# Forward pass of attention, gated FFN, SSD, Hyena and MLP blocks

A Trainium2 kernel in Tile, and a series of changes to it. Each change is traced through the code, then its result is given.

The kernel streams weights through `Stream`: each unit arrives by DMA in a `raw` tile, the scalar engine rounds halves into `hi`, and the vector engine writes the remainders into `lo`. The tensor engine multiplies these by activations split the same way and accumulates in `mm` PSUM tiles. Epilogues such as `qk` and `up_ev` are Python generators, and `tick` resumes each of them once, in list order, for every four weight tiles, so their instructions are interleaved with the matmuls in a fixed written order. Temporary tiles share a small number of slots per tag, while long-lived arrays such as `x`, `qrot` and `kn` are single buffers. Flags read by `until` and the `pend` sets read by `need` decide when a generator or a matmul may be written after the data it uses.

## The inputs

The reference program's inputs, by name, type and shape:

~~~text
x: float32 [1, 256, 2048]
norm1_g: float32 [2, 2048]
w_in: float32 [2, 2048, 3584]
q_norm_g: float32 [2, 128]
k_norm_g: float32 [2, 128]
sink: float32 [2, 8]
sgu_ln_g: float32 [2, 1024]
sgu_ln_b: float32 [2, 1024]
w_s: float32 [2, 8, 128, 128]
b_s: float32 [2, 8, 128]
attn_out_g: float32 [2, 1024]
sgu_out_g: float32 [2, 1024]
w_o: float32 [2, 2048, 2048]
norm2_g: float32 [2, 2048]
w_up: float32 [2, 2048, 11264]
conv_w: float32 [2, 3, 11264]
conv_b: float32 [2, 11264]
w_down: float32 [2, 5632, 2048]
c_2: float32 [1, 2048]
ctx_2: float32 [1, 256, 2048]
c_ctx_2: float32 [2048]
w_ada_2: float32 [1, 2048, 12288]
b_ada_2: float32 [1, 12288]
norm1_w_2: float32 [1, 2048]
w_in_2: float32 [1, 2048, 5664]
hy_conv_w_2: float32 [1, 3, 3072]
hy_conv_b_2: float32 [1, 3072]
filt_w1_2: float32 [1, 33, 64]
filt_b1_2: float32 [1, 64]
filt_freq_2: float32 [1, 64]
filt_w2_2: float32 [1, 64, 64]
filt_b2_2: float32 [1, 64]
filt_w3_2: float32 [1, 64, 4096]
hy_bias_2: float32 [1, 2, 1024]
hy_norm_w_2: float32 [1, 1024]
ssd_conv_w_2: float32 [1, 3, 1536]
ssd_conv_b_2: float32 [1, 1536]
dt_bias_2: float32 [1, 2, 16]
a_log_2: float32 [1, 2, 16]
ssd_d_2: float32 [1, 16]
ssd_norm_w_2: float32 [1, 1024]
w_out_2: float32 [1, 2048, 2048]
norm2_w_2: float32 [1, 2048]
w_mlp1_2: float32 [1, 2048, 8192]
w_mlp2_2: float32 [1, 8192, 2048]
final_norm_w_2: float32 [2048]
~~~

## The kernel

This version passes the check below. Parts that the changes do not touch are left out, as marked.

~~~python
import math
from contextlib import ExitStack
import numpy as np
import concourse.bass as bass
import concourse.tile as tile
from concourse import mybir
F32 = mybir.dt.float32
F32R = mybir.dt.float32r
ALU = mybir.AluOpType
AF = mybir.ActivationFunctionType
AX = mybir.AxisListType
PSUM = bass.MemoryType.PSUM
P = 128
T = 256
D = 2048
KT = D // P
NH = 8
FF_T = 44
EPS = 1e-6
UNIT = 16
HALF = 8
MAGIC = 12582912.0
TWO_PI = (6.28125, 0.0019350051879882812, 3.0199159819e-07)
PI_LO = 3.1415925
RAW_BUFS = 3
HI_BUFS = 5
LO_BUFS = 4
MM_BUFS = 5
WO_FIRST = 8
LEAD_IN = (4, 2)
LEAD_O = 3
LEAD_UP = 2
LEAD_DOWN = 2
DOWN_MERGED = True
ADA_UP = 0.17
ADA_DOWN = 0.5
FFN_PIECES = [(0, 15), (15, 30), (30, 44)]
def tiles(w, ks, ms):
    K, M = w.shape
    v = w.reshape(K // P, P, M // P, P)
    return v[ks, :, ms, :]
def order_a(m_list, k_list):
    ks = [k for m in m_list for k in k_list]
    ms = [m for m in m_list for k in k_list]
    return ks, ms
def order_b(m_list, k_list):
    ks = [k for k in k_list for m in m_list]
    ms = [m for k in k_list for m in m_list]
    return ks, ms
def order_m(m_list, k_list, first):
    a, b = order_b(m_list[:first], k_list)
    c, d = order_a(m_list[first:], k_list)
    return a + c, b + d
# ... lines 54 to 82 left out
def units_of(a, ks, ms):
    t = tiles(a, np.array(ks), np.array(ms))
    return t.reshape(-1, UNIT, P, P).transpose(0, 2, 1, 3).reshape(-1, P, UNIT * P)
def cols(v):
    v = np.asarray(v, np.float32).reshape(-1, P)
    return v.T
PV = {}
def _pv(name, n):
    PV[name] = (PV["_n"], n)
    PV["_n"] += n
# ... lines 93 to 125 left out
    def put(name, v):
        o, n = PV[name]
        pv[:, o:o + n] = cols(v)
# ... lines 129 to 164 left out
def constants():
# ... lines 166 to 171 left out
    s = np.sin(ang).T
    o["rope"] = np.concatenate([np.concatenate([c, c], 0), np.concatenate([s, -s], 0)], 1).astype(np.float32)
    i = np.arange(T)[:, None]
    j = np.arange(T)[None, :]
    m = np.where(np.abs(i - j) <= 128, 0.0, -1e30).astype(np.float32)
    o["mask"] = np.ascontiguousarray(m.reshape(2, P, T).transpose(1, 0, 2))
    o["ident"] = np.eye(P, dtype=np.float32)
    L = T
    w = 2 * np.pi * (np.arange(L) + 0.5) / (2 * L)
# ... lines 181 to 202 left out
def wait(n):
    for _ in range(n):
        yield
def late(n, g):
    yield from wait(n)
    yield from g
class Act:
    def __init__(self, t):
        self.t = t
        self.pend = set()
class Stream:
    def __init__(self, k, units):
        self.k = k
        self.units = units
        self.raw = {}
        self.his = {}
        self.dma_pos = 0
        self.hi_done = 0
        self.lo_done = 0
        self.cur = None
        self.cur_id = -1
        self.off = HALF
        self.halves = {}
        self.limit = 1 << 30
    def pump_dma(self, upto=1 << 30):
        nc = self.k.nc
        while self.dma_pos < min(self.units, self.lo_done // 2 + RAW_BUFS, upto):
            t = self.k.p_raw.tile([P, UNIT * P], F32, tag="raw", name="raw")
            w = self.k.i["wst"][self.dma_pos]
            if self.dma_pos == 0:
                h = HALF * P
                nc.sync.dma_start(out=t[:, :h], in_=w[:, :h])
                nc.sync.dma_start(out=t[:, h:], in_=w[:, h:])
            else:
                nc.sync.dma_start(out=t, in_=w)
            self.raw[self.dma_pos] = t
            self.dma_pos += 1
    def emit_hi(self):
        u, half = divmod(self.hi_done, 2)
        if u >= self.units:
            return False
        self.pump_dma()
        sl = self.raw[u][:, half * HALF * P:(half + 1) * HALF * P]
        hi = self.k.p_hi.tile([P, HALF, P], F32R, tag="hi", name="hi")
        self.k.nc.scalar.copy(out=hi.rearrange("p a b -> p (a b)"), in_=sl)
        self.his[self.hi_done] = (hi, sl)
        self.hi_done += 1
        return True
    def emit_lo(self):
        if self.lo_done >= 2 * self.units:
            return False
        u, half = divmod(self.lo_done, 2)
        hi, sl = self.his.pop(self.lo_done)
        lo = self.k.p_lo.tile([P, HALF, P], F32R, tag="lo", name="lo")
        self.k.nc.vector.tensor_tensor(
            out=lo.rearrange("p a b -> p (a b)"), in0=sl, in1=hi.rearrange("p a b -> p (a b)").bitcast(F32),
            op=ALU.subtract,
        )
        self.halves[self.lo_done] = (hi, lo)
        self.lo_done += 1
        if half == 1:
            self.raw.pop(u)
            self.pump_dma()
        return True
    def prefetch(self, cur):
        while self.hi_done < min(cur + HI_BUFS, self.limit):
            if not self.emit_hi():
                break
        while self.lo_done < min(cur + LO_BUFS, self.limit, self.hi_done):
            if not self.emit_lo():
                break
    def advance(self):
        self.halves.pop(self.cur_id, None)
        self.cur_id += 1
        self.prefetch(self.cur_id)
        self.cur = self.halves[self.cur_id]
        self.off = 0
    def tile(self, n=1):
        if self.off == HALF:
            self.advance()
        if self.off % 4 == 0:
            self.k.tick()
        o = self.off
        self.off += n
        hi, lo = self.cur
        return (
            hi[:, o:o + n].rearrange("p a b -> p (a b)"),
            lo[:, o:o + n].rearrange("p a b -> p (a b)"),
        )
class Prog:
    def __init__(self, tc, i, o, ctx):
        self.tc = tc
        self.nc = tc.nc
        self.i = i
        self.o = o
        self.ctx = ctx
        self.gens = []
        self.flags = set()
        self.rate = 0.0
    def pool(self, name, bufs=1, space=None, ctx=None):
        kw = {"space": space} if space is not None else {}
        return (ctx or self.ctx).enter_context(self.tc.tile_pool(name=name, bufs=bufs, **kw))
    def add(self, g):
        self.gens.append(g)
        return g
    def tick(self):
        for g in list(self.gens):
            try:
                next(g)
            except StopIteration:
                self.gens.remove(g)
    def drain(self, g=None):
        n = 0
        while self.gens if g is None else g in self.gens:
            self.tick()
            n += 1
            assert n < 10000
    def until(self, *names):
        while not all(n in self.flags for n in names):
            yield
    def need(self, act, k):
        n = 0
        while k in act.pend:
            self.tick()
            n += 1
            assert n < 10000, k
    def setup(self, units):
# ... lines 330 to 336 left out
        self.x = self.p_act.tile([P, KT, T], F32, name="x")
        self.u = [Act(self.p_act.tile([P, KT, 2, T], F32R, name=f"u{n}")) for n in range(2)]
        c = self.p_const
        self.pv = c.tile([P, PV["_n"]], F32, name="pv")
        self.ident = c.tile([P, P], F32, name="ident")
        self.ones = c.tile([P, P], F32, name="ones")
        self.eps = c.tile([P, 1], F32, name="eps")
        self.warm = c.tile([P, 1], F32, name="warm")
        self.acc = c.tile([P, T], F32, name="acc")
        self.vx = c.tile([P, T], F32, name="vx")
        self.rx = c.tile([P, T], F32, name="rx")
        self.vn = c.tile([P, 2], F32, name="vn")
        self.rn = c.tile([P, 2], F32, name="rn")
        self.mod = c.tile([P, 2, 96, 2], F32, name="mod")
        self.hdn = c.tile([64, T], F32, name="hdn")
        self.st = Stream(self, units)
    def col(self, name, j=0):
        o, n = PV[name]
        return self.pv[:, o + j:o + j + 1]
    def mmps(self):
        return self.p_mm.tile([P, 512], F32, tag="mm", name="mm")
    def aux(self):
        return self.p_aux.tile([P, 512], F32, tag="aux", name="aux")
    def mm3(self, d, hi, lo, act, k, first, last):
        nc = self.nc
        self.need(act, k)
        a = act.t[:, k]
        nc.tensor.matmul(d, lhsT=hi, rhs=a[:, 0], start=first, stop=False)
        nc.tensor.matmul(d, lhsT=hi, rhs=a[:, 1], start=False, stop=False)
        nc.tensor.matmul(d, lhsT=lo, rhs=a[:, 0], start=False, stop=last)
    def mm_a(self, ps, act, k, first, last, merged=False, dst=0):
        nc = self.nc
        hi, lo = self.st.tile()
        if merged:
            self.mm3(ps[:, dst * T:(dst + 1) * T], hi, lo, act, k, first, last)
            return
        self.need(act, k)
        a = act.t[:, k]
        nc.tensor.matmul(ps, lhsT=hi, rhs=a.rearrange("p a b -> p (a b)"), start=first, stop=False)
        nc.tensor.matmul(ps[:, T:2 * T], lhsT=lo, rhs=a[:, 0], start=False, stop=last)
    def mm_b(self, pss, act, k, n, first, last):
        nc = self.nc
        hi, lo = self.st.tile(n)
        self.need(act, k)
        for h in range(2):
            ps = pss[h][:, :n * P]
            ah = act.t[:, k, 0, h * P:(h + 1) * P]
            al = act.t[:, k, 1, h * P:(h + 1) * P]
            nc.tensor.matmul(ps, lhsT=ah, rhs=hi, start=first, stop=False)
            nc.tensor.matmul(ps, lhsT=ah, rhs=lo, start=False, stop=False)
            nc.tensor.matmul(ps, lhsT=al, rhs=hi, start=False, stop=last)
    def gemm_a(self, act, ks=range(KT), merged=False):
        return self.gemm_m(1, act, ks, merged)[0]
    def gemm_m(self, count, act, ks=range(KT), merged=False):
        pss = [self.mmps() for _ in range(count)]
        ks = list(ks)
        for n, k in enumerate(ks):
            for ps in pss:
                self.mm_a(ps, act, k, n == 0, n == len(ks) - 1, merged)
        return pss
    def put_hi(self, act, k, src, scale=None):
        nc = self.nc
        d = act.t[:, k, 0]
        if scale is None:
            nc.scalar.copy(out=d, in_=src)
        else:
            nc.scalar.activation(out=d, in_=src, func=AF.Copy, scale=scale)
    def put_lo(self, act, k, src, scale=None):
        nc = self.nc
        d = act.t[:, k]
        if scale is None:
            nc.vector.tensor_tensor(out=d[:, 1], in0=src, in1=d[:, 0].bitcast(F32), op=ALU.subtract)
        else:
            nc.vector.scalar_tensor_tensor(
                out=d[:, 1], in0=src, scalar=scale, in1=d[:, 0].bitcast(F32), op0=ALU.mult, op1=ALU.subtract
            )
        act.pend.discard(k)
    def sq(self, pool, src, first, acc):
        if first:
            self.nc.scalar.activation(out=acc, in_=src, func=AF.Square)
            return None
        s = pool.tile([P, T], F32, tag="sq", name="sq", bufs=2)
        self.nc.scalar.activation(out=s, in_=src, func=AF.Square)
        return s
    def sq_add(self, s, acc):
        if s is not None:
            self.nc.vector.tensor_tensor(out=acc, in0=acc, in1=s, op=ALU.add)
    def norm(self, name, r, acc, n, v=None, nat=None):
        nc = self.nc
        self.flags.discard(name)
        ps = self.aux()
        nc.tensor.matmul(ps[:, :T], lhsT=self.ones, rhs=acc, start=True, stop=True)
        w = T
        if nat is not None:
            for h in range(2):
                nc.tensor.matmul(
                    ps[:, T + h:T + h + 1], lhsT=acc[:, h * P:(h + 1) * P], rhs=self.ones[:, 0:1], start=True, stop=True
                )
        yield
        nc.scalar.activation(out=r, in_=ps[:, :T], func=AF.Sqrt, scale=1.0 / n, bias=self.eps)
        if nat is not None:
            rn, vn = nat
            nc.scalar.activation(out=rn, in_=ps[:, T:T + 2], func=AF.Sqrt, scale=1.0 / n, bias=self.eps)
            nc.vector.tensor_scalar(
                out=vn, in0=ps[:, T:T + 2], scalar1=1.0 / n, scalar2=EPS, op0=ALU.mult, op1=ALU.add
            )
        if v is not None:
            nc.vector.tensor_scalar(out=v, in0=ps[:, :T], scalar1=1.0 / n, scalar2=EPS, op0=ALU.mult, op1=ALU.add)
        yield
        nc.vector.reciprocal(out=r, in_=r)
        if nat is not None:
            nc.vector.reciprocal(out=rn, in_=rn)
        self.flags.add(name)
    def warm_sqrt(self):
        self.nc.scalar.activation(out=self.warm, in_=self.eps, func=AF.Sqrt)
    def load_x(self):
        nc = self.nc
        nc.gpsimd.memset(self.ones, 1.0)
        nc.gpsimd.memset(self.eps, EPS)
        o, n = PV["norm1_g0"]
        assert o == 0
        nc.scalar.dma_start(out=self.pv[:, 0:n], in_=self.i["pv"][:, 0:n])
        xq = lambda q: nc.sync.dma_start(out=self.x[:, 2 * q:2 * q + 2], in_=self.i["xT"][:, 2 * q:2 * q + 2])
        xq(0)
        self.st.pump_dma(1)
        for q in (1, 2):
            xq(q)
        self.st.pump_dma(2)
        for q in (3, 4, 5):
            xq(q)
        self.st.pump_dma(3)
        for q in (6, 7):
            xq(q)
        nc.scalar.dma_start(out=self.pv[:, n:], in_=self.i["pv"][:, n:])
        nc.scalar.dma_start(out=self.ident, in_=self.i["ident"])
        self.u[0].pend = set(range(KT))
        self.add(self.first_norm())
    def first_norm(self):
        nc = self.nc
        for k in range(KT):
            xk = self.x[:, k]
            g = self.col("norm1_g0", k)
            self.put_hi(self.u[0], k, xk, scale=g)
            self.put_lo(self.u[0], k, xk, scale=g)
            if k == 0:
                nc.scalar.activation(out=self.acc, in_=xk, func=AF.Square)
            else:
                s = (self.vx, self.rx)[k % 2]
                nc.scalar.activation(out=s, in_=xk, func=AF.Square)
                nc.vector.tensor_tensor(out=self.acc, in0=self.acc, in1=s, op=ALU.add)
            if k > 0:
                yield
        yield from wait(2)
        yield from self.norm("nx", self.rx, self.acc, D, v=self.vx, nat=(self.rn, self.vn))
    def mixer(self, l, ps0):
        nc = self.nc
        u0, u1 = self.u
        with ExitStack() as ctx:
            p = self.pool(f"mix{l}", ctx=ctx)
            rope = p.tile([P, 512], F32, name="rope")
            mask = p.tile([P, 2, T], F32, name="mask")
            sink = p.tile([P, NH], F32, name="sink")
            qb = p.tile([P, NH, P], F32, name="qb")
            wsT = p.tile([P, NH, P], F32, name="wsT")
            nc.sync.dma_start(out=rope, in_=self.i["rope"])
            nc.sync.dma_start(out=mask, in_=self.i["mask"])
            nc.sync.dma_start(out=sink, in_=self.i["sink"][:, l * NH:(l + 1) * NH])
            nc.sync.dma_start(out=qb, in_=self.i["bs"][l].rearrange("p (h q) -> p h q", h=NH))
            nc.sync.dma_start(out=wsT, in_=self.i["wsT"][l].rearrange("p (h q) -> p h q", h=NH))
            kg = p.tile([P, 512], F32, tag="pt", name="kg", bufs=1)
            qrot = p.tile([P, NH, T], F32, name="qrot")
            kn = p.tile([P, 2, T], F32, name="kn")
            v = p.tile([P, 2, T], F32, name="v")
            gv = p.tile([P, 2, NH * P], F32, name="gv")
            qs = p.tile([P, 2, NH], F32, name="qs")
            acca = p.tile([P, T], F32, name="acca")
            accs = p.tile([P, T], F32, name="accs")
            fl = lambda n: f"{n}.{l}"
            def tmp(tag, bufs=2):
                return p.tile([P, T], F32, tag=tag, name=tag, bufs=bufs)
            def qk(ps, h, is_q):
                c1 = tmp("c1")
                s = tmp("s", 3)
                nc.scalar.copy(out=c1, in_=ps[:, T:])
                yield
                nc.vector.tensor_tensor(out=s, in0=ps[:, :T], in1=c1, op=ALU.add)
                yield from wait(2)
                cg = rope if is_q else kg
                sq = tmp("sq")
                nc.scalar.activation(out=sq, in_=s, func=AF.Square)
                dst = qrot[:, h]
                t2 = tmp("t2")
                nc.vector.tensor_tensor(out=dst, in0=s, in1=cg[:, :T], op=ALU.mult)
                nc.vector.tensor_tensor(out=t2[0:64], in0=s[64:128], in1=cg[64:128, T:], op=ALU.mult)
                nc.vector.tensor_tensor(out=t2[64:128], in0=s[0:64], in1=cg[0:64, T:], op=ALU.mult)
                nc.vector.tensor_tensor(out=dst, in0=dst, in1=t2, op=ALU.add)
                yield from wait(2)
                a = self.aux()
                if is_q:
                    for b in range(2):
                        nc.tensor.matmul(
                            a[:, b:b + 1], lhsT=sq[:, b * P:(b + 1) * P], rhs=self.ones[:, 0:1], start=True, stop=True
                        )
                    yield
                    nc.vector.tensor_copy(out=qs[:, :, h], in_=a[:, 0:2])
                    self.flags.add(fl(f"q{h}"))
                    return
                nc.tensor.matmul(a[:, :T], lhsT=self.ones, rhs=sq, start=True, stop=True)
                yield from self.until("nx")
                yield
                w = tmp("t2")
                nc.vector.tensor_scalar(out=w, in0=self.vx, scalar1=EPS, scalar2=None, op0=ALU.mult)
                nc.vector.scalar_tensor_tensor(
                    out=w, in0=a[:, :T], scalar=1.0 / P, in1=w, op0=ALU.mult, op1=ALU.add
                )
                yield from wait(2)
                nc.scalar.activation(out=w, in_=w, func=AF.Sqrt)
                yield
                nc.vector.reciprocal(out=w, in_=w)
                nc.vector.tensor_tensor(out=kn[:, h - 6], in0=qrot[:, h], in1=w, op=ALU.mult)
                self.flags.add(fl(f"k{h - 6}"))
            def v_ev(pss):
                for b in range(2):
                    nc.scalar.activation(out=v[:, b], in_=pss[b][:, :T], func=AF.Copy, scale=self.rn[:, b:b + 1])
                self.flags.add(fl("v"))
                return
                yield
            def quad(g, b):
                s = p.tile([P, 4, T], F32, tag="s4", name="s4", bufs=1)
                for h2 in range(2):
                    a = self.aux()
                    for hh in (2 * h2, 2 * h2 + 1):
                        nc.tensor.matmul(
                            a[:, (hh % 2) * T:(hh % 2 + 1) * T], lhsT=qrot[:, 4 * g + hh, b * P:(b + 1) * P],
                            rhs=kn[:, g], start=True, stop=True,
                        )
                    yield
                    for hh in (2 * h2, 2 * h2 + 1):
                        h = 4 * g + hh
                        nc.vector.scalar_tensor_tensor(
                            out=s[:, hh], in0=a[:, (hh % 2) * T:(hh % 2 + 1) * T], scalar=qs[:, b, h:h + 1],
                            in1=mask[:, b], op0=ALU.mult, op1=ALU.add,
                        )
                mx = p.tile([P, 4], F32, tag="mx", name="mx", bufs=2)
                es = p.tile([P, 4], F32, tag="es", name="es", bufs=2)
                den = p.tile([P, 4], F32, tag="den", name="den", bufs=2)
                yield
                nc.vector.tensor_reduce(out=mx, in_=s, axis=AX.X, op=ALU.max)
                nc.vector.tensor_tensor(out=mx, in0=mx, in1=sink[:, 4 * g:4 * g + 4], op=ALU.max)
                nc.vector.tensor_tensor(out=es, in0=sink[:, 4 * g:4 * g + 4], in1=mx, op=ALU.subtract)
                nc.vector.tensor_scalar(out=mx, in0=mx, scalar1=-1.0, scalar2=None, op0=ALU.mult)
                yield from wait(2)
# ... lines 589 to 601 left out
                pt = p.tile([P, 2, 4, P], F32, tag="pt", name="pt", bufs=1)
                for kb in range(2):
                    a = self.aux()
                    for hh in range(4):
                        nc.tensor.transpose(a[:, hh * P:(hh + 1) * P], s[:, hh, kb * P:(kb + 1) * P], self.ident)
                    yield
                    nc.scalar.copy(out=pt[:, kb].rearrange("p a b -> p (a b)"), in_=a)
# ... lines 609 to 619 left out
                q4 = p.tile([P, 4, P], F32, tag="pt", name="q4", bufs=1)
# ... lines 621 to 642 left out
            def attention():
                yield from self.until(*[fl(f"q{h}") for h in range(8)], fl("k0"), fl("k1"), fl("v"))
                e = p.tile([P, 2], F32, name="qe")
# ... lines 646 to 674 left out
            def gv_ev(pss, n):
# ... lines 676 to 684 left out
                rr = p.tile([P, 2], F32, name="rr")
                mvs = []
                for b in range(2):
                    st = p.tile([P, 2, 6], F32, tag="bn", name="bn", bufs=2)
                    mv = p.tile([P, 2], F32, tag="mv", name="mv", bufs=2)
# ... lines 690 to 698 left out
                for b in range(2):
# ... lines 700 to 702 left out
                    )
                self.flags.add(fl("ln"))
            def gu_ev(ps, h):
                c1 = tmp("c1")
                s = tmp("s", 3)
                nc.scalar.copy(out=c1, in_=ps[:, T:])
                yield
# ... lines 710 to 712 left out
                nc.scalar.activation(out=s, in_=s, func=AF.Gelu_apprx_tanh)
                while fl("ln") not in self.flags:
                    yield
                    if fl("ln") in self.flags:
                        yield from wait(2)
                a = self.aux()
                for c in range(2):
                    nc.tensor.matmul(
                        a[:, c * P:(c + 1) * P], lhsT=gv[:, c, h * P:(h + 1) * P], rhs=wsT[:, h], start=True, stop=True
                    )
                yield
                t = p.tile([P, 2, P], F32, tag="t2", name="t2", bufs=2)
                for c in range(2):
                    nc.vector.scalar_tensor_tensor(
                        out=t[:, c], in0=a[:, c * P:(c + 1) * P], scalar=self.col(f"sgu_ln_g{l}", h), in1=qb[:, h],
                        op0=ALU.mult, op1=ALU.add,
                    )
                nc.vector.tensor_tensor(out=s, in0=s, in1=t.rearrange("p a b -> p (a b)"), op=ALU.mult)
                yield from wait(2)
                gcol = self.col(f"sgu_out_g{l}", h)
                self.put_hi(u1, 8 + h, s, scale=gcol)
                q = self.sq(p, s, h == 0, accs)
                yield
                self.put_lo(u1, 8 + h, s, scale=gcol)
                self.sq_add(q, accs)
                if h == NH - 1:
                    yield from wait(2)
                    yield from self.norm(fl("rs"), accs, accs, NH * P)
            u1.pend = set(range(KT))
            nc.vector.tensor_scalar(out=kg, in0=rope, scalar1=self.col(f"k_norm_g{l}"), scalar2=None, op0=ALU.mult)
            nc.vector.tensor_scalar(out=rope, in0=rope, scalar1=self.col(f"q_norm_g{l}"), scalar2=None, op0=ALU.mult)
            if l == 0:
                ps0 = self.gemm_m(LEAD_IN[0], u0)
            else:
                self.add(self.norm("nx", self.rx, self.acc, D, v=self.vx, nat=(self.rn, self.vn)))
            for j in range(10):
                n = 2 * j if ps0 else 0
                ps = ps0.pop(0) if ps0 else self.gemm_a(u0)
                if j < 2:
                    self.add(late(n, qk(ps, 6 + j, False)))
                else:
                    self.add(late(n, qk(ps, j - 2, True)))
            pss = [self.mmps(), self.mmps()]
            for k in range(KT):
                self.mm_b(pss, u0, k, 2, k == 0, k == KT - 1)
# ... lines 758 to 768 left out
            def wo_ev(ps, m):
                yield from self.until(fl("ra"), fl("rs"))
                xm = self.x[:, m]
                for d, r in ((0, acca), (1, accs)):
                    t = tmp("t2")
                    nc.vector.tensor_tensor(out=t, in0=ps[:, d * T:(d + 1) * T], in1=r, op=ALU.mult)
                    nc.vector.tensor_tensor(out=xm, in0=xm, in1=t, op=ALU.add)
                yield from wait(2)
                g = self.col(f"norm2_g{l}", m)
                self.put_hi(u0, m, xm, scale=g)
                q = self.sq(p, xm, m == 0, self.acc)
                yield
                self.put_lo(u0, m, xm, scale=g)
                self.sq_add(q, self.acc)
            self.flags.discard("nx")
            m = 0
            while m < 16:
                n = LEAD_O if m == 0 else 1
                pss = [self.mmps() for _ in range(n)]
                for k in range(KT):
                    for ps in pss:
                        self.mm_a(ps, u1, k, k % 8 == 0, k % 8 == 7, merged=True, dst=k // 8)
                if m == 0:
                    u0.pend = set(range(KT))
                for ps in pss:
                    self.add(wo_ev(ps, m))
                    m += 1
            pss = self.gemm_m(LEAD_UP, u0, merged=True)
            self.drain()
            return pss
    def ffn(self, l, next_gain, ps0):
        nc = self.nc
        u0, u1 = self.u
        with ExitStack() as ctx:
            p = self.pool(f"ffn{l}", ctx=ctx)
            self.add(self.ada(p, l))
            def up_ev(ps, c, res, j):
                h = p.tile([P, T], F32, tag="h", name="h", bufs=3)
                a = p.tile([P, T], F32, tag="a", name="a", bufs=4)
                yield from self.until("nx")
                nc.vector.tensor_tensor(out=h, in0=ps[:, :T], in1=self.rx, op=ALU.mult)
                yield from wait(2)
                nc.scalar.activation(
                    out=a, in_=h, func=AF.Identity, scale=self.col(f"conv_w1{l}", c), bias=self.col(f"conv_b{l}", c)
                )
                yield
                nc.vector.scalar_tensor_tensor(
                    out=a[:, 1:T], in0=h[:, 0:T - 1], scalar=self.col(f"conv_w0{l}", c), in1=a[:, 1:T],
                    op0=ALU.mult, op1=ALU.add,
                )
                nc.vector.scalar_tensor_tensor(
                    out=a[:, 0:T - 1], in0=h[:, 1:T], scalar=self.col(f"conv_w2{l}", c), in1=a[:, 0:T - 1],
                    op0=ALU.mult, op1=ALU.add,
                )
                res.append(a)
                if len(res) == 1:
                    yield from wait(2)
                    nc.scalar.activation(out=a, in_=a, func=AF.Silu)
                    self.flags.add((l, c))
                    return
                yield from self.until((l, c - FF_T))
                g = res[0]
                nc.vector.tensor_tensor(out=g, in0=g, in1=a, op=ALU.mult)
                yield from wait(2)
                self.put_hi(u1, j, g)
                yield
                self.put_lo(u1, j, g)
# ... lines 836 to 881 left out
    def ada(self, p, l):
# ... lines 883 to 885 left out
        sc = p.tile([P, na, D], F32, name="sc")
# ... lines 887 to 889 left out
        def load():
            nonlocal nxt
            if nxt < len(js):
                t = p.tile([P, D], F32, tag="ad", name="ad", bufs=2)
                nc.sync.dma_start(out=t, in_=self.i["ada"][js[nxt]])
                ring[js[nxt]] = t
                nxt += 1
# ... lines 897 to 907 left out
        for j in js:
            raw = ring.pop(j)
            for hf in range(2):
                for a in range(na):
# ... lines 912 to 915 left out
                    junk = p.tile([P, D // 2], F32, tag="junk", name="junk", bufs=1)
# ... lines 917 to 923 left out
    def modulation(self, a, chunk, dst):
        nc = self.nc
        o, _ = PV["b_ada"]
        m = self.mod[:, a, 16 * chunk:16 * chunk + 16]
        nc.vector.tensor_tensor(out=dst, in0=m[:, :, 0], in1=m[:, :, 1], op=ALU.add)
        nc.vector.tensor_tensor(
            out=dst, in0=dst, in1=self.pv[:, o + 16 * chunk:o + 16 * chunk + 16], op=ALU.add,
        )
    def gain(self, a, chunk, wname, dst):
        o, _ = PV[wname]
        self.modulation(a, chunk, dst)
        self.nc.vector.scalar_tensor_tensor(
            out=dst, in0=dst, scalar=1.0, in1=self.pv[:, o:o + 16], op0=ALU.add, op1=ALU.mult
        )
    def ctx_stats(self, p):
        nc = self.nc
        self.accc = p.tile([P, T], F32, name="accc")
        self.gc = p.tile([P, KT], F32, name="gc")
        self.shc = p.tile([P, KT], F32, name="shc")
        for q in range(4):
            cx = p.tile([P, 4, T], F32, tag="cx", name="cx", bufs=2)
# ... lines 945 to 954 left out
    def ctx_norm(self, p):
# ... lines 956 to 960 left out
        for q in range(4):
            cx = p.tile([P, 4, T], F32, tag="cx", name="cx", bufs=2)
# ... lines 963 to 965 left out
            for k in range(4):
                t = p.tile([P, T], F32, tag="ct", name="ct", bufs=2)
# ... lines 968 to 976 left out
    def filter_mlp(self, p):
        nc = self.nc
        fw = p.tile([64, 131], F32, name="fw")
        ft = p.tile([33, T], F32, name="ft")
# ... lines 981 to 984 left out
        for n in range(2):
# ... lines 986 to 989 left out
            y = p.tile([64, T], F32, tag="fy", name="fy", bufs=2)
            kk = p.tile([64, T], F32, tag="fk", name="fk", bufs=1)
# ... lines 992 to 1026 left out
    def norm_all(self, p, act, g, sh, burst, per):
# ... lines 1028 to 1032 left out
        for k in range(KT + 2):
            if k < KT:
                t = p.tile([P, T], F32, tag="t2", name="t2", bufs=4)
# ... lines 1036 to 1049 left out
    def block2(self):
        with ExitStack() as ctx:
            p = self.pool("b2", ctx=ctx)
            g1 = p.tile([P, KT], F32, name="g1")
            with ExitStack() as ctx2:
                pp = self.pool("ssd", ctx=ctx2)
                held = self.ssd(pp, g1)
            with ExitStack() as ctx2:
                pp = self.pool("hy", ctx=ctx2)
                self.hyena(pp, g1, held)
    def ssd(self, pp, g1):
# ... lines 1061 to 1063 left out
        xs = pp.tile([P, 8, T], F32, name="xs")
        cT = pp.tile([P, 2, T], F32, name="cT")
        bT = pp.tile([P, 2, T], F32, name="bT")
        st = pp.tile([P, 2, 2, 512], F32, name="st")
        dtl = pp.tile([P, 2, 32], F32, name="dtl")
        acs = pp.tile([P, 2, 32], F32, name="acs")
        acT = pp.tile([32, T], F32, name="acT")
        tri = pp.tile([P, 2, 2, T + 1], F32, name="tri")
        with ExitStack() as ctx3:
            pc = self.pool("ctx", ctx=ctx3)
            gl = pc.tile([P, KT], F32, name="gl")
            shl = pc.tile([P, KT], F32, name="shl")
# ... lines 1076 to 1082 left out
            wd = pc.tile([P, KT, 32], F32, tag="xw", name="wd", bufs=1)
            dtv = pc.tile([P, 64], F32, name="dtv")
# ... lines 1085 to 1087 left out
            wdh = pc.tile([P, KT, 32], F32R, name="wdh")
            wdl = pc.tile([P, KT, 32], F32R, name="wdl")
            bcn = pc.tile([P, 2, 2, P], F32, name="bcn")
            xcn = pc.tile([P, 2, 8 * P], F32, name="xcn")
            dt4 = pc.tile([P, 4, 32], F32, name="dt4")
            dta = pc.tile([P, 4, 32], F32, name="dta")
            wct = pc.tile([P, 2, 32], F32, name="wct")
# ... lines 1095 to 1105 left out
            def ctx_ev(ps, m):
                a = pc.tile([P, T], F32, tag="ca", name="ca", bufs=2)
# ... lines 1108 to 1118 left out
            def dt_gen():
# ... lines 1120 to 1137 left out
                sp = lambda nm: pc.tile([P, 4, 32], F32, tag=nm, name=nm, bufs=1)
# ... lines 1139 to 1195 left out
            def states():
                yield from self.until("dt", *[f"ctx{m}" for m in range(10)])
                for d in range(2):
                    pss = [self.mmps(), self.mmps()]
                    for s in range(2):
                        xw = pc.tile([P, 16, 64], F32, tag="xw", name="xw", bufs=1)
# ... lines 1202 to 1215 left out
            for m in (8, 9):
                ps = self.mmps()
                for k in range(KT):
                    hi, lo = st_.tile()
# ... lines 1220 to 1233 left out
            for m in range(8):
                pl = self.mmps()
                for k in range(KT):
                    hi, lo = st_.tile()
# ... lines 1238 to 1247 left out
        with ExitStack() as ctx3:
            pc = self.pool("lat", ctx=ctx3)
            xn = pc.tile([P, 2, 8 * P], F32, name="xn")
            gm = pc.tile([P, 2, 2, 384], F32, name="gm")
            accg = [self.vx, self.rx]
            def prep():
                def trans(s, q):
                    a = self.aux()
                    for j in range(4):
                        nc.tensor.transpose(a[:, j * P:(j + 1) * P], xs[:, 4 * q + j, s * P:(s + 1) * P], self.ident)
                    yield
                    nc.scalar.copy(out=xn[:, s, q * 512:(q + 1) * 512], in_=a)
# ... lines 1260 to 1275 left out
            def pair(j):
# ... lines 1277 to 1280 left out
                sel = pc.tile([32, 2, P], F32, tag="sel", name="sel", bufs=1)
# ... lines 1282 to 1297 left out
                def diff(hh, a):
                    h = 2 * j + hh
                    e = pc.tile([P, 2, 384], F32, tag="e", name="e", bufs=2)
                    for d, s, l0, l1, off in parts:
                        nc.vector.tensor_scalar(
                            out=e[:, d, off:off + l1 - l0], in0=a[:, d * T + l0:d * T + l1],
                            scalar1=acs[:, s, d * 16 + h:d * 16 + h + 1], scalar2=0.0, op0=ALU.subtract, op1=ALU.min,
                        )
                    return e
                def weigh(hh, e):
                    h = 2 * j + hh
                    for d, s, l0, l1, off in parts:
                        nc.vector.scalar_tensor_tensor(
                            out=e[:, d, off:off + l1 - l0], in0=e[:, d, off:off + l1 - l0],
                            scalar=dtl[:, s, d * 16 + h:d * 16 + h + 1], in1=gm[:, g, d, off:off + l1 - l0],
                            op0=ALU.mult, op1=ALU.mult,
                        )
                def mix(hh, e):
                    h = 2 * j + hh
                    for n, (d, s, l0, l1, off) in enumerate((parts[0], parts[3], parts[1], parts[2])):
                        nc.tensor.matmul(
                            py[hh * 64:(hh + 1) * 64, l0:l1], lhsT=xn[:, s, h * 64:(h + 1) * 64],
                            rhs=e[:, d, off:off + l1 - l0], start=n == 0, stop=n == 3,
                        )
# ... lines 1322 to 1341 left out
                ef = pc.tile([P, 512], F32, tag="ef", name="ef", bufs=1)
# ... lines 1343 to 1355 left out
            def zg_ev(ps, j):
                g = j // 4
                z = pc.tile([P, T], F32, tag="z", name="z", bufs=2)
# ... lines 1359 to 1391 left out
    def hyena(self, pp, g1, held):
        nc = self.nc
        u0, u1 = self.u
        dft = pp.tile([P, 2, 512], F32, name="dft")
        idft = pp.tile([P, 4, T], F32, name="idft")
        nc.scalar.dma_start(out=dft, in_=self.i["dft"])
        nc.scalar.dma_start(out=idft, in_=self.i["idft"])
        def filt(c, res):
            f3 = pp.tile([64, 512], F32, tag="f3", name="f3", bufs=1)
            wn = pp.tile([P, 2, 2 * P], F32, tag="wn", name="wn", bufs=1)
# ... lines 1402 to 1404 left out
            hw = pp.tile([P, 2, 2, 2, P], F32, tag="hw", name="hw", bufs=1)
            pm = pp.tile([P, 2, 2, 2, P], F32, tag="pm", name="pm", bufs=1)
            kf = pp.tile([P, 2, 2, 2, P], F32, tag="kf", name="kf", bufs=3)
            rn = pp.tile([P, 2], F32, tag="rn", name="rn", bufs=3)
# ... lines 1409 to 1445 left out
        def convs(ps, c, i, res):
            a = pp.tile([P, T], F32, tag="hc", name="hc", bufs=7)
            res.append(a)
            yield from self.conv(ps[:, :T], i * 8 + c, "hy", a, 4)
            self.flags.add(f"hc{c}.{i}")
        def hy(c, fres, cres):
# ... lines 1452 to 1455 left out
            for o in range(2):
# ... lines 1457 to 1459 left out
                zb = pp.tile([P, T], F32, tag="zb", name="zb", bufs=2)
                nc.scalar.activation(out=zb, in_=z, func=AF.Copy, scale=self.col(f"hy_bias{o}", c))
                yield
                zn = pp.tile([P, 2, P], F32, tag="zn", name="zn", bufs=2)
# ... lines 1464 to 1472 left out
                ta = pp.tile([P, 2, 2, P], F32, tag="ta", name="ta", bufs=1)
                tb = pp.tile([P, 2, 2, P], F32, tag="tb", name="tb", bufs=1)
# ... lines 1475 to 1478 left out
                y = pp.tile([P, 4, P], F32, tag="y", name="y", bufs=1)
# ... lines 1480 to 1494 left out
            sq = pp.tile([P, T], F32, tag="hq", name="hq", bufs=1)
# ... lines 1496 to 1525 left out
        def wout_ev(ps, m):
            xm = self.x[:, m]
            nc.vector.scalar_tensor_tensor(
                out=xm, in0=ps, scalar=g1[:, m:m + 1], in1=xm, op0=ALU.mult, op1=ALU.add
            )
            yield
            s = self.sq(pp, xm, m == 0, self.acc)
            yield
            self.sq_add(s, self.acc)
# ... lines 1535 to 1537 left out
        for m in range(nf):
            for k in range(8, 16):
                hi, lo = self.st.tile()
                self.mm3(pss[m], hi, lo, u0, k, k == 8 and m % 2 == 0, False)
        for m in range(nf):
            for k in range(8):
                hi, lo = self.st.tile()
                self.mm3(pss[m], hi, lo, u0, k, False, k == 7 and m % 2 == 1)
            if m % 2 == 1:
                self.add(wout_ev(pss[m - 1], m - 1))
                self.add(wout_ev(pss[m], m))
        order = list(range(8, 16)) + list(range(8))
        for m in range(nf, 16):
            ps = self.gemm_a(u0, order, merged=True)
            self.add(wout_ev(ps[:, :T], m))
        self.warm_sqrt()
        self.drain()
    def mlp(self):
        nc = self.nc
        u0, u1 = self.u
        with ExitStack() as ctx:
            p = self.pool("mlp", ctx=ctx)
            g2 = p.tile([P, KT], F32, name="g2")
            gl = p.tile([P, KT], F32, name="gl2")
            shl = p.tile([P, KT], F32, name="shl2")
            self.gain(0, 4, "norm2_w", gl)
            self.modulation(0, 3, shl)
            self.modulation(0, 5, g2)
            self.add(self.norm_all(p, u1, gl, shl, 4, 1))
            self.tick()
            def up_ev(ps, j):
                c1 = p.tile([P, T], F32, tag="c1", name="c1", bufs=2)
                s = p.tile([P, T], F32, tag="s", name="s", bufs=4)
                nc.scalar.copy(out=c1, in_=ps[:, T:])
                yield
                nc.vector.tensor_tensor(out=s, in0=ps[:, :T], in1=c1, op=ALU.add)
                nc.vector.scalar_tensor_tensor(out=s, in0=s, scalar=0.0, in1=s, op0=ALU.max, op1=ALU.mult)
                yield from wait(2)
                self.put_hi(u0, j, s)
                yield
                self.put_lo(u0, j, s)
# ... lines 1579 to 1589 left out
            for pc in range(4):
                u0.pend = set()
                j = 0
                while j < 16:
                    for n, ps in enumerate(self.gemm_m(4 if pc + j == 0 else 1, u1)):
                        u0.pend.add(j)
                        self.add(late(2 * n, up_ev(ps, j)))
                        j += 1
                m = 0
                while m < 16:
                    for ps in self.gemm_m(LEAD_DOWN if m == 0 else 1, u0):
                        self.add(down_ev(ps, m, pc == 3))
                        m += 1
            self.warm_sqrt()
# ... lines 1604 to 1606 left out
            for m in range(KT):
                xm = self.x[:, m]
                nc.vector.scalar_tensor_tensor(
                    out=xm, in0=xm, scalar=self.col("final_w", m), in1=self.rx, op0=ALU.mult, op1=ALU.mult
                )
                if m % 4 == 3:
                    nc.sync.dma_start(out=self.o["out"][:, m - 3:m + 1], in_=self.x[:, m - 3:m + 1])
def program(tc, i, o, stop=None):
    with ExitStack() as ctx:
        k = Prog(tc, i, o, ctx)
        with tc.manual_schedule():
# ... lines 1618 to 1620 left out
            for l in range(2):
                ps = k.mixer(l, ps)
                ps = k.ffn(l, "norm1_g1" if l == 0 else None, ps)
                if stop == "l0":
                    tc.nc.sync.dma_start(out=o["dbg"], in_=k.x)
                    return
            k.block2()
            k.mlp()
def kernel(**inputs):
    import concourse.bacc as _bacc
    from concourse.bass_utils import run_bass_kernel_spmd as _run
    arrays = host(inputs)
    nc = _bacc.Bacc("TRN2", target_bir_lowering=False, num_devices=1)
    i = {
        n: nc.dram_tensor(f"in_{n}", a.shape, mybir.dt.from_np(a.dtype), kind="ExternalInput").ap()
        for n, a in arrays.items()
    }
    o = {"out": nc.dram_tensor("out", (P, KT, T), F32, kind="ExternalOutput").ap()}
# ... lines 1639 to 1644 left out
~~~

## The check

Each version is built for the chip and then run in the instruction-level simulator with its race detector on. The run must end, and the outputs must be finite and agree with the reference within bounds. A version can fail by a data race (a PSUM bank conflict among them), a semaphore race, a deadlock, NaN or inf, wrong values, a read of memory that it has not written, or a refusal by the build. The simulator fills memory that was never written with NaN and refuses most reads of bytes that still belong to an earlier tile. Tile gives a tile its slot at its first write; tiles of one tag take their slots in the order in which the code first writes them, while other ready work may be reordered; a deadlock over slots is found when the kernel is built.

## Change 1, to the kernel above

~~~diff
--- before.py
+++ after.py
@@ -203,9 +203,6 @@
 def wait(n):
     for _ in range(n):
         yield
-def late(n, g):
-    yield from wait(n)
-    yield from g
 class Act:
     def __init__(self, t):
         self.t = t
@@ -746,12 +743,11 @@
             else:
                 self.add(self.norm("nx", self.rx, self.acc, D, v=self.vx, nat=(self.rn, self.vn)))
             for j in range(10):
-                n = 2 * j if ps0 else 0
                 ps = ps0.pop(0) if ps0 else self.gemm_a(u0)
                 if j < 2:
-                    self.add(late(n, qk(ps, 6 + j, False)))
+                    self.add(qk(ps, 6 + j, False))
                 else:
-                    self.add(late(n, qk(ps, j - 2, True)))
+                    self.add(qk(ps, j - 2, True))
             pss = [self.mmps(), self.mmps()]
             for k in range(KT):
                 self.mm_b(pss, u0, k, 2, k == 0, k == KT - 1)
@@ -1591,9 +1587,9 @@
                 u0.pend = set()
                 j = 0
                 while j < 16:
-                    for n, ps in enumerate(self.gemm_m(4 if pc + j == 0 else 1, u1)):
+                    for ps in self.gemm_m(4 if pc + j == 0 else 1, u1):
                         u0.pend.add(j)
-                        self.add(late(2 * n, up_ev(ps, j)))
+                        self.add(up_ev(ps, j))
                         j += 1
                 m = 0
                 while m < 16:
~~~

The change deletes `late` and adds the `qk` generators in `mixer` and the `up_ev` generators in `mlp` without a start delay. Two things are to be checked: whether each `s` tile that concurrent `qk` generators write can get one of its three slots without waiting on later work of the same engine, and whether the same holds for the `c1` and `s` tiles of `up_ev` in `mlp`.

In layer 0 `ps0 = self.gemm_m(LEAD_IN[0], u0)` returns four PSUM tiles. For `j` from 0 to 3, `ps0.pop(0)` reaches no tick, so four `qk` generators share their first tick. The first resumption writes four `c1` copies and the second four adds into `s`. The reads of `s` come on the fourth, behind `yield from wait(2)`. The vector order is therefore add 1, 2, 3, 4, and then the multiplies with `cg`.

`s = tmp("s", 3)` has three slots, which adds 1 to 3 take. Add 4 waits for one of them. Each is freed only after its multiplies, and those stand behind add 4 under `tc.manual_schedule()`. The Trainium skill (PSUM — Partial Sum Buffer) calls the VectorE queue strict FIFO. Add 4 waits on the multiplies and the multiplies wait on add 4.

In `mlp` four `up_ev` also start together. The slot that `c1` copy 3 waits for is freed by add 1, which precedes every other add, and `s` has four slots. That place holds, but the circle in `mixer` is already closed.

Verdict: it deadlocks.

Result: the version deadlocked.

~~~text
DeadlockException: Deadlock detected!
Tile s_404 (needed by I-421, InstTensorTensor from kernel.py::519) is waiting for a slot of tag 's' (without tag= or offset=, a tile's tag is its name) of pool 'mix0' (bufs=3); all of that tag's slots are held by s_395, s_398, s_401.
Tile raw_489 (needed by I-490, InstDMACopy from kernel.py::234) is waiting for a slot of tag 'raw' (without tag= or offset=, a tile's tag is its name) of pool 'raw' (bufs=3); all of that tag's slots are held by raw_279, raw_337, raw_392.
Tile aux_506 (needed by I-507, InstMatmult from kernel.py::534) is waiting for a slot of tag 'aux' (without tag= or offset=, a tile's tag is its name) of pool 'aux' (bufs=3); all of that tag's slots are held by aux_414, aux_502, aux_504.
[cut]
~~~

## Change 2, to the kernel above

~~~diff
--- before.py
+++ after.py
@@ -25,6 +25,8 @@
 RAW_BUFS = 3
 HI_BUFS = 5
 LO_BUFS = 4
+HI_AHEAD = 4
+LO_AHEAD = 3
 MM_BUFS = 5
 WO_FIRST = 8
 LEAD_IN = (4, 2)
@@ -32,8 +34,8 @@
 LEAD_UP = 2
 LEAD_DOWN = 2
 DOWN_MERGED = True
-ADA_UP = 0.17
-ADA_DOWN = 0.5
+ADA_UP = 0.2
+ADA_DOWN = 0.36
 FFN_PIECES = [(0, 15), (15, 30), (30, 44)]
 def tiles(w, ks, ms):
     K, M = w.shape
@@ -224,14 +226,15 @@
         self.off = HALF
         self.halves = {}
         self.limit = 1 << 30
-    def pump_dma(self, upto=1 << 30):
+    def pump_dma(self, upto=1 << 30, split=None):
         nc = self.k.nc
         while self.dma_pos < min(self.units, self.lo_done // 2 + RAW_BUFS, upto):
             t = self.k.p_raw.tile([P, UNIT * P], F32, tag="raw", name="raw")
             w = self.k.i["wst"][self.dma_pos]
-            if self.dma_pos == 0:
+            if split is not None:
                 h = HALF * P
                 nc.sync.dma_start(out=t[:, :h], in_=w[:, :h])
+                split()
                 nc.sync.dma_start(out=t[:, h:], in_=w[:, h:])
             else:
                 nc.sync.dma_start(out=t, in_=w)
@@ -265,10 +268,10 @@
             self.pump_dma()
         return True
     def prefetch(self, cur):
-        while self.hi_done < min(cur + HI_BUFS, self.limit):
+        while self.hi_done < min(cur + HI_AHEAD, self.limit):
             if not self.emit_hi():
                 break
-        while self.lo_done < min(cur + LO_BUFS, self.limit, self.hi_done):
+        while self.lo_done < min(cur + LO_AHEAD, self.limit, self.hi_done):
             if not self.emit_lo():
                 break
     def advance(self):
@@ -458,18 +461,15 @@
         nc.scalar.dma_start(out=self.pv[:, 0:n], in_=self.i["pv"][:, 0:n])
         xq = lambda q: nc.sync.dma_start(out=self.x[:, 2 * q:2 * q + 2], in_=self.i["xT"][:, 2 * q:2 * q + 2])
         xq(0)
-        self.st.pump_dma(1)
-        for q in (1, 2):
-            xq(q)
-        self.st.pump_dma(2)
-        for q in (3, 4, 5):
-            xq(q)
-        self.st.pump_dma(3)
-        for q in (6, 7):
-            xq(q)
-        nc.scalar.dma_start(out=self.pv[:, n:], in_=self.i["pv"][:, n:])
-        nc.scalar.dma_start(out=self.ident, in_=self.i["ident"])
+        self.st.pump_dma(1, split=lambda: xq(1))
+        xq(2)
+        self.st.pump_dma(2, split=lambda: xq(3))
+        xq(4)
+        self.st.pump_dma(3, split=lambda: xq(5))
+        xq(6)
+        xq(7)
         self.u[0].pend = set(range(KT))
+        self.st.limit = 1
         self.add(self.first_norm())
     def first_norm(self):
         nc = self.nc
@@ -478,13 +478,19 @@
             g = self.col("norm1_g0", k)
             self.put_hi(self.u[0], k, xk, scale=g)
             self.put_lo(self.u[0], k, xk, scale=g)
+            self.st.limit = 2 + (k + 1) // 2
+            if k % 2 == 0:
+                yield
+        self.st.limit = 1 << 30
+        for k in range(KT):
+            xk = self.x[:, k]
             if k == 0:
                 nc.scalar.activation(out=self.acc, in_=xk, func=AF.Square)
             else:
                 s = (self.vx, self.rx)[k % 2]
                 nc.scalar.activation(out=s, in_=xk, func=AF.Square)
+                yield
                 nc.vector.tensor_tensor(out=self.acc, in0=self.acc, in1=s, op=ALU.add)
-            if k > 0:
                 yield
         yield from wait(2)
         yield from self.norm("nx", self.rx, self.acc, D, v=self.vx, nat=(self.rn, self.vn))
@@ -542,18 +548,16 @@
                     self.flags.add(fl(f"q{h}"))
                     return
                 nc.tensor.matmul(a[:, :T], lhsT=self.ones, rhs=sq, start=True, stop=True)
+                yield
+                w = kn[:, h - 6]
+                nc.vector.tensor_scalar(out=w, in0=a[:, :T], scalar1=1.0 / P, scalar2=None, op0=ALU.mult)
                 yield from self.until("nx")
-                yield
-                w = tmp("t2")
-                nc.vector.tensor_scalar(out=w, in0=self.vx, scalar1=EPS, scalar2=None, op0=ALU.mult)
-                nc.vector.scalar_tensor_tensor(
-                    out=w, in0=a[:, :T], scalar=1.0 / P, in1=w, op0=ALU.mult, op1=ALU.add
-                )
+                nc.vector.scalar_tensor_tensor(out=w, in0=self.vx, scalar=EPS, in1=w, op0=ALU.mult, op1=ALU.add)
                 yield from wait(2)
                 nc.scalar.activation(out=w, in_=w, func=AF.Sqrt)
                 yield
                 nc.vector.reciprocal(out=w, in_=w)
-                nc.vector.tensor_tensor(out=kn[:, h - 6], in0=qrot[:, h], in1=w, op=ALU.mult)
+                nc.vector.tensor_tensor(out=w, in0=qrot[:, h], in1=w, op=ALU.mult)
                 self.flags.add(fl(f"k{h - 6}"))
             def v_ev(pss):
                 for b in range(2):
@@ -739,8 +743,22 @@
                     yield from wait(2)
                     yield from self.norm(fl("rs"), accs, accs, NH * P)
             u1.pend = set(range(KT))
-            nc.vector.tensor_scalar(out=kg, in0=rope, scalar1=self.col(f"k_norm_g{l}"), scalar2=None, op0=ALU.mult)
-            nc.vector.tensor_scalar(out=rope, in0=rope, scalar1=self.col(f"q_norm_g{l}"), scalar2=None, op0=ALU.mult)
+            def consts():
+                if l == 0:
+                    yield from wait(5)
+                    o, n = PV["norm1_g0"]
+                    nc.sync.dma_start(out=self.pv[:, n:], in_=self.i["pv"][:, n:])
+                    nc.sync.dma_start(out=self.ident, in_=self.i["ident"])
+                nc.sync.dma_start(out=rope, in_=self.i["rope"])
+                nc.sync.dma_start(out=mask, in_=self.i["mask"])
+                nc.sync.dma_start(out=sink, in_=self.i["sink"][:, l * NH:(l + 1) * NH])
+                nc.sync.dma_start(out=qb, in_=self.i["bs"][l].rearrange("p (h q) -> p h q", h=NH))
+                nc.sync.dma_start(out=wsT, in_=self.i["wsT"][l].rearrange("p (h q) -> p h q", h=NH))
+                yield from wait(6 if l == 0 else 2)
+                nc.vector.tensor_scalar(out=kg, in0=rope, scalar1=self.col(f"k_norm_g{l}"), scalar2=None, op0=ALU.mult)
+                nc.vector.tensor_scalar(out=rope, in0=rope, scalar1=self.col(f"q_norm_g{l}"), scalar2=None, op0=ALU.mult)
+                self.flags.add(fl("gain"))
+            self.add(consts())
             if l == 0:
                 ps0 = self.gemm_m(LEAD_IN[0], u0)
             else:
~~~

The change splits and reorders the opening loads, shortens the weight prefetch, retunes `ADA_UP` and `ADA_DOWN`, restructures `first_norm`, moves the gain setup into `consts`, and builds the key norm in `kn`. Two things are to be checked: whether `kg` and `rope` hold their scaled values when `qk` reads them, and whether `qrot[:, 6]` and `qrot[:, 7]` still hold the keys at the final multiply into `kn`.

Count ticks from the first weight tile. In layer 0 `consts` yields 5 + 6 times, so both scalings are written on tick 12. The 64 tiles of `self.gemm_m(LEAD_IN[0], u0)` take 16 ticks, so the first `qk` starts on tick 17 and reads `kg` on tick 20. In layer 1 `consts` scales on its third resumption, and each `qk`, added behind it, reads on its fourth. Both loads of `rope` precede the scaling, so the gains are in place.

`first_norm` yields 8 times in its first loop, 30 in its second, then 2 and 2, so "nx" is set on tick 43. Both key generators leave `yield from self.until("nx")` there and write `nc.vector.tensor_tensor(out=w, in0=qrot[:, h], in1=w, op=ALU.mult)` on tick 46.

Query head 6 is `j` = 8. Each `gemm_a` takes four ticks, so it is added after tick 36 and overwrites `qrot[:, 6]` on its fourth resumption, tick 40. Head 7 overwrites `qrot[:, 7]` on tick 44. `kn` is then built from queries, and the attention scores are wrong.

Verdict: it gives wrong values.

Result: the version gave wrong values.

~~~text
output 0 (1, 256, 2048): relative error 1.239e+00 (under 2e-2 is asked for); farthest at (0, 162, 1604): 8.334722518920898 for -5.005353927612305
~~~

## Change 3, to the kernel above

~~~diff
--- before.py
+++ after.py
@@ -746,12 +746,11 @@
             else:
                 self.add(self.norm("nx", self.rx, self.acc, D, v=self.vx, nat=(self.rn, self.vn)))
             for j in range(10):
-                n = 2 * j if ps0 else 0
                 ps = ps0.pop(0) if ps0 else self.gemm_a(u0)
                 if j < 2:
-                    self.add(late(n, qk(ps, 6 + j, False)))
+                    self.add(qk(ps, 6 + j, False))
                 else:
-                    self.add(late(n, qk(ps, j - 2, True)))
+                    self.add(qk(ps, j - 2, True))
             pss = [self.mmps(), self.mmps()]
             for k in range(KT):
                 self.mm_b(pss, u0, k, 2, k == 0, k == KT - 1)
@@ -1591,9 +1590,9 @@
                 u0.pend = set()
                 j = 0
                 while j < 16:
-                    for n, ps in enumerate(self.gemm_m(4 if pc + j == 0 else 1, u1)):
+                    for ps in self.gemm_m(4 if pc + j == 0 else 1, u1):
                         u0.pend.add(j)
-                        self.add(late(2 * n, up_ev(ps, j)))
+                        self.add(up_ev(ps, j))
                         j += 1
                 m = 0
                 while m < 16:
~~~

The change keeps `late` defined but adds the `qk` generators in `mixer` and the `up_ev` generators in `mlp` directly, with no staggered start. Two things are to be checked: whether the four `up_ev` generators of the first group in `mlp` fit the slots of `c1` and `s`, and whether the leading `qk` generators can all obtain `s` slots in the order in which the vector engine's instructions are written.

In `mlp` the first group comes from `gemm_m(4, u1)`, and its four `up_ev` generators share a tick. `c1` has two slots: copy 3 waits for add 1, which reads only the first `ps` and the first `c1`, so the scalar queue moves on. `s` has `bufs=4`, one slot per generator. A fifth generator is added after four more ticks and first writes `s` on its second resumption, behind the four `put_lo` reads. This place holds.

In `mixer`, layer 0, `LEAD_IN[0]` is 4, and popping `ps0` ticks nothing, so four `qk` generators also advance in step. Their second resumptions write four adds into `s` back to back. The multiplies that read `s` follow two ticks later.

`tmp("s", 3)` gives slots to the first three adds. The fourth needs one of those tiles released, yet each still has vector multiplies to come, queued behind the fourth add under `tc.manual_schedule()`. By the Trainium skill (PSUM — Partial Sum Buffer) that engine is strict FIFO, so no slot is ever returned and the vector queue stops.

Verdict: it deadlocks.

Result: the version deadlocked.

~~~text
DeadlockException: Deadlock detected!
Tile s_404 (needed by I-421, InstTensorTensor from kernel.py::522) is waiting for a slot of tag 's' (without tag= or offset=, a tile's tag is its name) of pool 'mix0' (bufs=3); all of that tag's slots are held by s_395, s_398, s_401.
Tile raw_489 (needed by I-490, InstDMACopy from kernel.py::237) is waiting for a slot of tag 'raw' (without tag= or offset=, a tile's tag is its name) of pool 'raw' (bufs=3); all of that tag's slots are held by raw_279, raw_337, raw_392.
Tile aux_506 (needed by I-507, InstMatmult from kernel.py::537) is waiting for a slot of tag 'aux' (without tag= or offset=, a tile's tag is its name) of pool 'aux' (bufs=3); all of that tag's slots are held by aux_414, aux_502, aux_504.
[cut]
~~~

## Change 4, to the kernel above

~~~diff
--- before.py
+++ after.py
@@ -1591,9 +1591,9 @@
                 u0.pend = set()
                 j = 0
                 while j < 16:
-                    for n, ps in enumerate(self.gemm_m(4 if pc + j == 0 else 1, u1)):
+                    for ps in self.gemm_m(4 if pc + j == 0 else 1, u1):
                         u0.pend.add(j)
-                        self.add(late(2 * n, up_ev(ps, j)))
+                        self.add(up_ev(ps, j))
                         j += 1
                 m = 0
                 while m < 16:
~~~

The change adds the `up_ev` generators in `mlp` without the delay of `2 * n` ticks, so the four of the first group start on the same tick. Two things are to be checked: whether the two `c1` slots are released by vector work that does not depend on a later `c1` write, and whether the four `s` slots cover every `up_ev` in flight.

`late(2 * n, ...)` delayed only the second to fourth generators of the group where `pc + j == 0`; elsewhere `n` is 0. All four of that group now write their `c1` copies on one tick and their adds on the next. Copies 1 and 2 take the two slots. Copy 3 waits for add 1, which needs the finished first `ps`, the first `c1` and a free `s` slot, and which precedes the other adds on the vector queue. Copy 4 waits for add 2 in the same way. No `lo` subtraction is written between the two ticks, and the one written before them reads a `hi` copied one prefetch earlier, because `HI_BUFS` is 5 and `LO_BUFS` is 4. No slot depends on a later `c1` write.

`s` has `bufs=4`, so adds 1 to 4 each get a slot. Every generator writes `put_hi` on its fourth resumption and `put_lo` on its fifth. The next `gemm_m(1, u1)` takes 16 tiles, which is four ticks. Generator 5 therefore starts on tick 5 and writes `s` on tick 6, behind the four `put_lo` reads. Later generators are four ticks apart, so at most two overlap.

Verdict: it passes the check.

Result: the version passed the check.

## Change 5, to the kernel above

~~~diff
--- before.py
+++ after.py
@@ -25,6 +25,8 @@
 RAW_BUFS = 3
 HI_BUFS = 5
 LO_BUFS = 4
+HI_AHEAD = 4
+LO_AHEAD = 3
 MM_BUFS = 5
 WO_FIRST = 8
 LEAD_IN = (4, 2)
@@ -224,7 +226,7 @@
         self.off = HALF
         self.halves = {}
         self.limit = 1 << 30
-    def pump_dma(self, upto=1 << 30):
+    def pump_dma(self, upto=1 << 30, split=None):
         nc = self.k.nc
         while self.dma_pos < min(self.units, self.lo_done // 2 + RAW_BUFS, upto):
             t = self.k.p_raw.tile([P, UNIT * P], F32, tag="raw", name="raw")
@@ -458,18 +460,15 @@
         nc.scalar.dma_start(out=self.pv[:, 0:n], in_=self.i["pv"][:, 0:n])
         xq = lambda q: nc.sync.dma_start(out=self.x[:, 2 * q:2 * q + 2], in_=self.i["xT"][:, 2 * q:2 * q + 2])
         xq(0)
-        self.st.pump_dma(1)
-        for q in (1, 2):
-            xq(q)
-        self.st.pump_dma(2)
-        for q in (3, 4, 5):
-            xq(q)
-        self.st.pump_dma(3)
-        for q in (6, 7):
-            xq(q)
-        nc.scalar.dma_start(out=self.pv[:, n:], in_=self.i["pv"][:, n:])
-        nc.scalar.dma_start(out=self.ident, in_=self.i["ident"])
+        self.st.pump_dma(1, split=lambda: xq(1))
+        xq(2)
+        self.st.pump_dma(2, split=lambda: xq(3))
+        xq(4)
+        self.st.pump_dma(3, split=lambda: xq(5))
+        xq(6)
+        xq(7)
         self.u[0].pend = set(range(KT))
+        self.st.limit = 2
         self.add(self.first_norm())
     def first_norm(self):
         nc = self.nc
@@ -478,13 +477,19 @@
             g = self.col("norm1_g0", k)
             self.put_hi(self.u[0], k, xk, scale=g)
             self.put_lo(self.u[0], k, xk, scale=g)
+            self.st.limit = 2 + (k + 1) // 2
+            if k % 2 == 0:
+                yield
+        self.st.limit = 1 << 30
+        for k in range(KT):
+            xk = self.x[:, k]
             if k == 0:
                 nc.scalar.activation(out=self.acc, in_=xk, func=AF.Square)
             else:
                 s = (self.vx, self.rx)[k % 2]
                 nc.scalar.activation(out=s, in_=xk, func=AF.Square)
+                yield
                 nc.vector.tensor_tensor(out=self.acc, in0=self.acc, in1=s, op=ALU.add)
-            if k > 0:
                 yield
         yield from wait(2)
         yield from self.norm("nx", self.rx, self.acc, D, v=self.vx, nat=(self.rn, self.vn))
@@ -498,11 +503,6 @@
             sink = p.tile([P, NH], F32, name="sink")
             qb = p.tile([P, NH, P], F32, name="qb")
             wsT = p.tile([P, NH, P], F32, name="wsT")
-            nc.sync.dma_start(out=rope, in_=self.i["rope"])
-            nc.sync.dma_start(out=mask, in_=self.i["mask"])
-            nc.sync.dma_start(out=sink, in_=self.i["sink"][:, l * NH:(l + 1) * NH])
-            nc.sync.dma_start(out=qb, in_=self.i["bs"][l].rearrange("p (h q) -> p h q", h=NH))
-            nc.sync.dma_start(out=wsT, in_=self.i["wsT"][l].rearrange("p (h q) -> p h q", h=NH))
             kg = p.tile([P, 512], F32, tag="pt", name="kg", bufs=1)
             qrot = p.tile([P, NH, T], F32, name="qrot")
             kn = p.tile([P, 2, T], F32, name="kn")
@@ -521,7 +521,10 @@
                 yield
                 nc.vector.tensor_tensor(out=s, in0=ps[:, :T], in1=c1, op=ALU.add)
                 yield from wait(2)
+                yield from self.until(fl("gain"))
                 cg = rope if is_q else kg
+                if is_q and h >= 6:
+                    yield from self.until(fl(f"k{h - 6}"))
                 sq = tmp("sq")
                 nc.scalar.activation(out=sq, in_=s, func=AF.Square)
                 dst = qrot[:, h]
@@ -542,18 +545,16 @@
                     self.flags.add(fl(f"q{h}"))
                     return
                 nc.tensor.matmul(a[:, :T], lhsT=self.ones, rhs=sq, start=True, stop=True)
+                yield
+                w = kn[:, h - 6]
+                nc.vector.tensor_scalar(out=w, in0=a[:, :T], scalar1=1.0 / P, scalar2=None, op0=ALU.mult)
                 yield from self.until("nx")
-                yield
-                w = tmp("t2")
-                nc.vector.tensor_scalar(out=w, in0=self.vx, scalar1=EPS, scalar2=None, op0=ALU.mult)
-                nc.vector.scalar_tensor_tensor(
-                    out=w, in0=a[:, :T], scalar=1.0 / P, in1=w, op0=ALU.mult, op1=ALU.add
-                )
+                nc.vector.scalar_tensor_tensor(out=w, in0=self.vx, scalar=EPS, in1=w, op0=ALU.mult, op1=ALU.add)
                 yield from wait(2)
                 nc.scalar.activation(out=w, in_=w, func=AF.Sqrt)
                 yield
                 nc.vector.reciprocal(out=w, in_=w)
-                nc.vector.tensor_tensor(out=kn[:, h - 6], in0=qrot[:, h], in1=w, op=ALU.mult)
+                nc.vector.tensor_tensor(out=w, in0=qrot[:, h], in1=w, op=ALU.mult)
                 self.flags.add(fl(f"k{h - 6}"))
             def v_ev(pss):
                 for b in range(2):
@@ -739,8 +740,22 @@
                     yield from wait(2)
                     yield from self.norm(fl("rs"), accs, accs, NH * P)
             u1.pend = set(range(KT))
-            nc.vector.tensor_scalar(out=kg, in0=rope, scalar1=self.col(f"k_norm_g{l}"), scalar2=None, op0=ALU.mult)
-            nc.vector.tensor_scalar(out=rope, in0=rope, scalar1=self.col(f"q_norm_g{l}"), scalar2=None, op0=ALU.mult)
+            def consts():
+                if l == 0:
+                    yield from wait(5)
+                    o, n = PV["norm1_g0"]
+                    nc.sync.dma_start(out=self.pv[:, n:], in_=self.i["pv"][:, n:])
+                    nc.sync.dma_start(out=self.ident, in_=self.i["ident"])
+                nc.sync.dma_start(out=rope, in_=self.i["rope"])
+                nc.sync.dma_start(out=mask, in_=self.i["mask"])
+                nc.sync.dma_start(out=sink, in_=self.i["sink"][:, l * NH:(l + 1) * NH])
+                nc.sync.dma_start(out=qb, in_=self.i["bs"][l].rearrange("p (h q) -> p h q", h=NH))
+                nc.sync.dma_start(out=wsT, in_=self.i["wsT"][l].rearrange("p (h q) -> p h q", h=NH))
+                yield from wait(6 if l == 0 else 2)
+                nc.vector.tensor_scalar(out=kg, in0=rope, scalar1=self.col(f"k_norm_g{l}"), scalar2=None, op0=ALU.mult)
+                nc.vector.tensor_scalar(out=rope, in0=rope, scalar1=self.col(f"q_norm_g{l}"), scalar2=None, op0=ALU.mult)
+                self.flags.add(fl("gain"))
+            self.add(consts())
             if l == 0:
                 ps0 = self.gemm_m(LEAD_IN[0], u0)
             else:
~~~

The change passes `split` callbacks from `load_x` to `pump_dma`, restructures `first_norm`, moves the constant loads and gains into `consts`, and makes `qk` wait on flags while building the key norm in `kn`. Two things are to be checked: whether every slice of `x` is loaded before `first_norm` reads it, and whether `qrot[:, 6]` and `qrot[:, 7]` keep the keys until `kn` is finished.

`xq(q)` loads `self.x[:, 2 * q:2 * q + 2]`. `load_x` now calls it directly for q = 0, 2, 4, 6 and 7, and passes q = 1, 3 and 5 as `split=lambda: xq(1)` and its two siblings. `pump_dma` accepts `split=None` in its signature, but its body still tests `if self.dma_pos == 0:` and never calls `split`. Three DMAs are thus never issued, and columns 2, 3, 6, 7, 10 and 11 of `x` have no writer before `first_norm`.

`first_norm` handles k = 0 on its first resumption and k = 1 on its second, both covered by `xq(0)`. It then goes on to k = 2, where `self.put_hi(self.u[0], k, xk, scale=g)` reads `x[:, 2]`. That memory was never written, and the check counts such a read as a failure.

For `qrot`, query heads 6 and 7 pass `yield from self.until(fl(f"k{h - 6}"))` before they write `dst`. The flag is added after the final multiply into `kn`, and both instructions are vector work written in that order. That place holds, but the read of `x[:, 2]` comes first.

Verdict: it reads memory that it has not written, or goes out of bounds.

Result: the version read memory that it had not written, or went out of bounds.

~~~text
RuntimeError: Attempt to read data for sbuf tensor x_78 (id: 6) accessed memory that's uninitialized
~~~
